# A change to a kernel

A Trainium2 kernel in raw Bass. Each change is traced through the code before it is run; then its result is given, and at the end why.

## The inputs

From the reference program:

~~~python
D_MODEL = 1024
BATCH = 1
SEQ = 256
DEPTH = 2
CTX_LEN = 256
GRID_W = 64
N_MOD = 9
D_FF = 2816
NORM_EPS = 1e-6
RWKV_HEAD = 64
D_RWKV = 3 * D_MODEL // 4
RWKV_HEADS = D_RWKV // RWKV_HEAD
DECAY_RANK = 64
ICLR_RANK = 64
GATE_RANK = 128
DECAY_SCALE = 0.606531
GN_EPS = 64e-5
D_FOURIER = D_MODEL // 4
FOURIER_GROUPS = 4
FOURIER_GROUP = D_FOURIER // FOURIER_GROUPS
D_A_IN = 3 * D_RWKV + DECAY_RANK + ICLR_RANK + GATE_RANK
D_EVEN_IN = D_A_IN + D_FOURIER
D_MIX_EVEN = D_RWKV + D_FOURIER
D_CONV = 3 * D_MODEL // 4
CONV_WIDTH = 31
POOL_WIDTHS = (2, 4, 8, 16)
D_POOL = D_MODEL // 4
POOL_GROUP = D_POOL // len(POOL_WIDTHS)
D_ODD_IN = 2 * D_CONV + D_POOL
D_MIX_ODD = D_CONV + D_POOL
HEAD_DIM = 64
ATTN_GROUPS = ((128, 1), (512, 4), (2048, 16))
N_GROUPS = len(ATTN_GROUPS)
HEADS_PER_GROUP = 6
N_ATTN_HEADS = N_GROUPS * HEADS_PER_GROUP
ATTN_WIDTH = N_ATTN_HEADS * HEAD_DIM
ATTN_OUT_WIDTH = HEADS_PER_GROUP * HEAD_DIM
NUM_BUCKETS = 32
MAX_DISTANCE = 2048
def setup_inputs(seed=0):
    out = dict(first_inputs(seed))
    for name, value in second_inputs(seed + 1).items():
        if name != "x":
            out[name + "_2"] = value
    return out
def setup_inputs(seed=0):
    import zlib
    import numpy as np
    out = dict(_drawn_inputs(seed))
    spreads = {}
    factors = {'ctx': 3.959,
     'c_ctx': 5.756,
     'e_k_k': 7.526,
     'e_gn_w': 7.342,
     'e_gn_b': 28.0,
     'o_conv_b': 8.0,
     'o_cnorm_g': 6.131,
     'o_pool_scale': 4.365,
     'rel_bias_2': 8.0,
     'b_in_2': 8.0}
    for name, (base, spread) in spreads.items():
        noise = np.random.default_rng([zlib.crc32(name.encode()), seed]).standard_normal(out[name].shape)
        drawn = base * np.exp(spread * noise) if base else spread * noise
        out[name] = __import__('jax').numpy.asarray(drawn.astype(out[name].dtype))
    for name, factor in factors.items():
        out[name] = (out[name] * factor).astype(out[name].dtype)
    return out
~~~

## The kernel

This version passes the check below. Parts that the changes do not touch are left out, as marked.

~~~python
from contextlib import ExitStack, contextmanager
import numpy as np
import concourse.bass as bass
from concourse import mybir
F32 = mybir.dt.float32
ALU = mybir.AluOpType
ACT = mybir.ActivationFunctionType
AX_X = mybir.AxisListType.X
P = 128
D = 1024
KD = D // P
SEQ = 256
DFF = 2816
KF = DFF // P
RW = 768
KR = RW // P
# ... lines 17 to 19 left out
CONVW = 31
POOLW = (2, 4, 8, 16)
LAT = SEQ // P
BOTH_TILES = range(6, 19)
HEADS = 6
GROUPS = ((128, 1), (512, 4), (2048, 16))
RET_H = 4
ALPHA = 4 ** 0.25
NEG = -1.0e30
RING = 4
SLOT = 2048
DOWN_SLOT = 11 * P
STREAM = []
ADA_TILES = 72
ADA_PAIRS = 2 * ADA_TILES // 2
ADA_RING = 8
ADA_FIRST = 8
ADA_ORDER = tuple(range(KD, 2 * KD)) + tuple(range(KD)) + tuple(range(2 * KD, 2 * ADA_TILES))
# ... lines 38 to 59 stand in the diff
    table, slot, group = {}, 0, 0
    for name, slots, per_group, cut, matrix, layer, col in STREAM:
        st = Stage()
        st.slots, st.per_group, st.cut, st.matrix, st.layer, st.col = slots, per_group, cut, matrix, layer, col
        st.first, st.group = slot, group
        table[name] = st
        slot, group = slot + slots, group + slots // per_group
    return table
ST = place_stages()
VEC = {}
# ... lines 70 to 74 left out
    VEC[_name] = (_at, _n)
    _at += _n
NVEC = _at
# ... lines 78 to 81 left out
    def step(self, name):
        engine = name.split(".")[0]
        assert name not in self.found, name
        self.count[engine] = self.count.get(engine, 0) + 1
        self.found[name] = [self.count[engine], 0]
        if engine in self.open:
            self.open[engine].append(name)
        return self.sems[engine], 1
    def past(self, name, i=0):
        if self.known is None:
            return self.sems[name.split(".")[0]], 1
        at, per = self.known[name]
        return self.sems[name.split(".")[0]], (at + per * i if per else at)
    @contextmanager
    def loop(self, eng, engine, turns):
        start = self.count.get(engine, 0)
        self.open[engine] = []
        with eng.Fori(0, turns) as i:
            yield i
        per = self.count.get(engine, 0) - start
        for name in self.open.pop(engine):
            self.found[name][1] = per
        self.count[engine] = start + per * turns
# ... lines 105 to 109 left out
        self.pos = (st.first + j) % RING
        self.turn = (st.first + j) // RING + i
        g = j // st.per_group
        self.group = st.group + g + (RING // st.per_group) * i
        self.par = (st.group + g) % 2
        self.opens = j % st.per_group == 0
        self.closes = j % st.per_group == st.per_group - 1
        self.half = j % st.per_group
        self.item = g + (RING // st.per_group) * i
def program(nc, A, known):
    S = Steps(known)
    step, past = S.step, S.past
    with ExitStack() as ctx:
        def sb(name, *shape):
            return ctx.enter_context(nc.sbuf_tensor(name, [P, *shape], F32))
        def sem(name):
            return ctx.enter_context(nc.semaphore(name))
        ring = sb("ring", RING, SLOT)
        h = sb("h", 2, KD, SEQ)
        y = sb("y", 2, KD, SEQ)
        vec = sb("vec", NVEC)
        mod = sb("mod", 2, NMOD, KD, 2)
        gain = sb("gain", 2, 3, KD, 2)
        gate = sb("gate", 2, 3, KD, 2)
        ones = sb("ones", P)
        blk = sb("blk", P)
        ident = sb("ident", P)
        rs = sb("rs", 2, SEQ)
        sg = sb("sg", 2, 2 * SEQ)
        arena_floats = 36500
        arena = sb("arena", arena_floats)
        ps = ctx.enter_context(nc.psum_tensor("ps", [P, 8, 512], F32))
        cursor = [0]
        def take(*shape):
            n = int(np.prod(shape))
            ap = arena[:, cursor[0]:cursor[0] + n]
            cursor[0] += n
            assert cursor[0] <= arena_floats, (cursor[0], shape)
            letters = "abcde"[:len(shape)]
            if len(shape) > 1:
                ap = ap.rearrange(f"p ({' '.join(letters)}) -> p {' '.join(letters)}",
                                  **dict(zip(letters[1:], shape[1:])))
            return ap
        def V(name, k=0, n=1):
            at = VEC[name][0]
            if isinstance(k, int):
                return vec[:, at + k:at + k + n]
            return vec[:, bass.ds(k + at, n)]
        for e in ("pe", "dve", "act", "pool"):
            S.sems[e] = sem(f"{e}_step")
        cond_in = sem("cond_in")
        ada_landed = [sem(f"ada{k}_landed") for k in range(ADA_RING)]
# ... lines 162 to 167 stand in the diff
        pool_in = sem("pool_params_in")
        two_in = sem("block_two_params_in")
        bias_out = sem("bias_out")
        strips_in = sem("strips_in")
        brow_in = sem("brow_in")
        out_done = sem("out_done")
        def slots(eng, engine, name, peel=False):
            st = ST[name]
            full, rest = divmod(st.slots, RING)
            begin = 0
            if peel or full == 1:
                for j in range(RING):
                    s = Slot(st, 0, j)
                    s.key = f"{name}_p{j}"
                    yield s
                begin = 1
            if full - begin > 0:
                with S.loop(eng, engine, full - begin) as i:
                    for j in range(RING):
                        s = Slot(st, i + begin, j)
                        s.i, s.key = i, f"{name}_{j}"
                        yield s
            for j in range(rest):
                s = Slot(st, full, j)
                s.i, s.key = 0, f"{name}_r{j}"
                yield s
        def slots_flat(name):
            st = ST[name]
            for j in range(st.slots):
                s = Slot(st, 0, 0)
                s.i, s.l, s.n, s.key = 0, j, st.first + j, f"{name}_u{j}"
                s.pos, s.turn = (st.first + j) % RING, (st.first + j) // RING
                g = j // st.per_group
                s.group, s.par, s.item = st.group + g, (st.group + g) % 2, g
# ... lines 202 to 207 stand in the diff
        z_f = take(2, SEQ)
        omu, hmu, omka = take(20), take(20), take(6)
        masks_at = cursor[0]
# ... lines 211 to 224 left out
        cursor[0] = big_at
# ... lines 226 to 252 left out
        cursor[0] = 0
        u_pad = take(KR, SEQ + CONVW - 1)
        u_acc = take(KR, SEQ)
        u_sq = take(KR, SEQ)
# ... lines 257 to 259 left out
        pool_at = cursor[0]
        band = take(4, 2, SEQ)
# ... lines 262 to 271 stand in the diff
        ada_products = take(2, D)
        cursor[0] = 0
# ... lines 274 to 286 left out
        cursor[0] = scratch_at
# ... lines 288 to 294 left out
        def tile_of(s, m, n=SEQ):
            return ps[:, s.par, m * SEQ:(m + 1) * SEQ] if n == SEQ else ps[:, 2 * s.par + m, 0:n]
# ... lines 297 to 321 left out
        def landed_by(name, s):
            return 16 * (s.turn + 1)
# ... lines 324 to 340 left out
        def _(pool):
# ... lines 342 to 361 left out
            for p in range(-1, UNITS):
# ... lines 363 to 368 left out
                if unit(p + 1):
                    if (p + 1) % 2 == 0 and p > 0:
                        pool.wait_ge(*past(f"pe.up{(p + 1) // 2}"))
                        pool.dma_start(ups, A["ups"][(p + 1) // 2 + 1]).then_inc(ups_in, 16)
                    elif p == -1:
                        pool.wait_ge(*past("pe.up0"))
                        pool.dma_start(ups, A["ups"][1]).then_inc(ups_in, 16)
# ... lines 376 to 378 left out
                    level_of(p + 1, 0)
                    if unit(p):
# ... lines 381 to 404 stand in the diff
            def linear(name, x, n, kts=KD, tiles=2, rows=P):
                st = ST[name]
                for s in slots(pe, "pe", name):
                    pe.wait_ge(landed[s.pos], landed_by(name, s))
                    if s.opens:
                        pe.wait_ge(psum_free, s.group + 1)
                    for m in range(tiles):
# ... lines 412 to 418 left out
                    last.then_inc(slots_used, 1)
            def linear_tok(name, x):
                for s in slots(pe, "pe", name):
# ... lines 422 to 427 left out
                    last.then_inc(slots_used, 1)
# ... lines 429 to 434 left out
            def norm(name, segs):
                sum_tiles(f"{name}_sum", [y[:, 0:segs, k, :] for k in range(KD)],
                          seg2(4)[:, 0:segs], lambda k: f"act.{name}_sq{k // 4}" if k % 4 == 0 else None)
                pe.wait_ge(*past(f"act.{name}_y"))
            def ffn(name, x, n):
                linear(name + "_gu", x, n)
# ... lines 441 to 446 stand in the diff
            pe.wait_ge(mats_in, 48)
            norm("n0", 2)
            ffn("f1_0", y2, 512)
            norm("n1", 2)
            for s in slots_flat("e_in"):
                pe.wait_ge(landed[s.pos], landed_by("e_in", s))
                pe.wait_ge(psum_free, s.group + 1)
                for m in range(2):
                    both = 2 * s.l + m in BOTH_TILES
# ... lines 456 to 459 left out
                last.then_inc(slots_used, 1)
            pe.wait_ge(psum_free, released("e_out"))
# ... lines 462 to 718 left out
            for p in range(-1, UNITS + 2):
                for lev in range(1, LEVELS):
# ... lines 721 to 725 left out
                    between(p, 2 * lev)
                if unit(p):
                    halves_x(p)
                between(p, 2 * LEVELS - 1)
                if unit(p):
                    halves_t(p)
                between(p, 2 * LEVELS)
# ... lines 733 to 746 stand in the diff
                              start=(k == 0), stop=(k == CONVW - 1))
                last.then_inc(*step(f"pe.conv{n}"))
            pe.wait_ge(pool_in, 16)
# ... lines 750 to 760 left out
            sum_tiles("cn_sum", [u_sq[:, k] for k in range(KR)], ps[:, 4, 0:SEQ],
                      lambda k: "act.cn_sq" if k == 0 else None)
            pe.wait_ge(*past("act.cn_y"))
# ... lines 764 to 770 stand in the diff
                .then_inc(*step("pe.dist"))
            for l in range(2):
                if l == 0:
                    pe.wait_ge(*past("act.n6_y"))
                linear(f"qk_a{l}", h1, SEQ)
                linear_tok(f"v_a{l}", h1)
                def half_slot(s, name, m, by_token):
                    if m == 0:
                        pe.wait_ge(landed[s.pos], landed_by(name, s))
                        pe.wait_ge(psum_free, s.group + 1)
# ... lines 781 to 884 left out
                linear(f"rp{l}", lambda k: g_r[:, k], SEQ, kts=16, tiles=1)
                pe.wait_ge(psum_free, released(f"out{l}"))
                linear(f"out{l}", y1, SEQ)
                def layer_norm(name):
                    sum_tiles(f"{name}_mean", [h[:, 0, k] for k in range(KD)], ps[:, 4, 0:SEQ], lambda k: None)
                    sum_tiles(f"{name}_var", [h[:, 0, k] for k in range(KD)], ps[:, 5, 0:SEQ],
                              lambda k: f"act.{name}_sq" if k == 0 else None)
# ... lines 892 to 899 stand in the diff
            f = nc.scalar.activation
            def norm(name, before, segs, l, idx, final=False):
                act.wait_ge(psum_free, released(before))
# ... lines 903 to 908 left out
                for k in range(KD):
                    if name == "n0":
                        act.wait_ge(*past(f"dve.ada_sum{ada_sum_of(ADA_FIRST + k)}"))
                    act.wait_ge(*past(f"dve.{name}_y{k}"))
                    if final:
                        last = f(h[:, 0, k], y[:, 0, k], ACT.Copy)
                    else:
                        for sgm in range(segs):
# ... lines 917 to 926 stand in the diff
            f(cond, cond, ACT.Silu).then_inc(*step("act.cond"))
            act.wait_ge(vec_in, 16)
            act.wait_ge(x_in, 16)
            norm("n0", "f1_0_gu", 2, 0, 0)
            for s in slots_flat("f1_0_gu"):
                act.wait_ge(slots_used, s.n + 1)
                f(sg[:, s.par], ps[:, 2 * s.par, :], ACT.Silu).then_inc(*step(f"act.{s.key}"))
            norm("n1", "e_in", 2, 0, 1)
            act.wait_ge(psum_free, released("e_out"))
# ... lines 936 to 938 left out
            for c in range(LAT):
                act.wait_ge(*past(f"pe.four_c{c}"))
                f(four[:, c].rearrange("p a b -> p (a b)"), ps[:, 4 + c, :], ACT.Copy).then_inc(*step(f"act.four_c{c}"))
            act.wait_ge(*past("pe.four_t"))
            f(y[:, 0, 6:8, :].rearrange("p a b -> p (a b)"), ps[:, 0, :], ACT.Copy).then_inc(*step("act.four_out"))
            flat = lambda ap: ap.rearrange("p h c t -> p (h c t)")
# ... lines 945 to 1039 left out
            for p in range(-1, UNITS + 2):
                for lev in range(1, LEVELS + 1):
# ... lines 1042 to 1050 left out
                    if lev == 5:
                        rhs_copy(p - 1, 3)
                        if unit(p):
# ... lines 1054 to 1062 stand in the diff
                f(sig_b[:, s.par], tile_of(s, 1), ACT.Sigmoid).then_inc(*step(f"act.{s.key}"))
            act.wait_ge(*past("pe.pool"))
            f(p_ch[0:64].rearrange("p a b -> p (a b)"), ps[0:64, 5:7, :].rearrange("p a b -> p (a b)"), ACT.Copy) \
# ... lines 1066 to 1068 left out
                .then_inc(*step("act.cn_sq"))
            act.wait_ge(*past("pe.cn_sum"))
            f(rs[:, 0], ps[:, 4, 0:SEQ], ACT.Sqrt, bias=V("eps6"), scale=1.0 / RW).then_inc(*step("act.cn_std"))
# ... lines 1072 to 1078 stand in the diff
            act.wait_ge(bias_out, 16)
            act.dma_start(strip, strips).then_inc(strips_in, 16)
            for l in range(2):
# ... lines 1082 to 1109 left out
                for i in range(HALVES + 1):
                    _, h_o, h_m, h_v, _, _ = retention_at(i)
                    if i and i % 2 == 0:
# ... lines 1113 to 1116 left out
                        else:
                            pair = gates[:, 2 * at - 16:2 * at - 14]
# ... lines 1119 to 1131 left out
                def layer_norm(name, which):
# ... lines 1133 to 1135 left out
                    f(rs[:, 0], ps[:, 5, 0:SEQ], ACT.Sqrt, bias=V("eps5"), scale=1.0 / D).then_inc(*step(f"act.{name}_std"))
                    for k in range(KD):
                        act.wait_ge(*past(f"dve.{name}_y{k}"))
                        last = f(h[:, 0, k], h[:, 0, k], ACT.Identity, bias=V("ln", (4 * l + 2 * which + 1) * KD + k))
                    last.then_inc(*step(f"act.{name}_y" if (l, which) != (1, 1) else "act.final"))
# ... lines 1141 to 1147 stand in the diff
            tt, ts, stt = nc.vector.tensor_tensor, nc.vector.tensor_scalar, nc.vector.scalar_tensor_tensor
            links = [0]
# ... lines 1150 to 1154 left out
            def norm(name, segs, gains):
                v.wait_ge(*past(f"act.{name}_std"))
                nc.vector.reciprocal(rs[:, 0:segs], rs[:, 0:segs]).then_inc(*step(f"dve.{name}_rstd"))
                v.wait_ge(*past(f"dve.{name}_rstd"))
                for k in range(KD):
# ... lines 1160 to 1171 stand in the diff
                        continue
                    v.wait_ge(slots_used, s.n + 1)
                    for m in range(tiles):
                        k = tiles * s.item + m
                        for sgm in range(segs):
                            at = (3 * l + which) * 2 * KD
                            hv = h[:, sgm, bass.ds(k, 1), :].rearrange("p a b -> p (a b)")
                            assert segs == 1
# ... lines 1180 to 1185 stand in the diff
            nc.vector.memset(rs[:], 0.0).then_inc(psum_free, 2)
            nc.vector.memset(mod[:], 0.0).then_inc(*step("dve.mod_zero"))
# ... lines 1188 to 1190 left out
            def adaln(count):
                for n in range(ada_at[0], min(ada_at[0] + count, 2 * ADA_TILES)):
                    l, col = divmod(ADA_ORDER[n], ADA_TILES)
# ... lines 1194 to 1445 left out
            for p in range(-1, UNITS + 2):
# ... lines 1447 to 1473 left out
                minus_u(before, 3)
                fill(p, 11)
                if own:
                    joined(p)
                chunk_out(before, 3)
# ... lines 1479 to 1490 stand in the diff
            for s in slots(v, "dve", "o_in"):
                v.wait_ge(*past(f"act.{s.key}", s.i))
                tt(u_pad[:, bass.ds(s.l, 1), 15:15 + SEQ].rearrange("p a b -> p (a b)"), tile_of(s, 0),
                   sig_b[:, s.par], ALU.mult).then_inc(psum_free, 1)
            for s in slots(v, "dve", "o_q"):
                v.wait_ge(slots_used, s.n + 1)
                nc.vector.tensor_copy(q_tok, tiles_of(s)).then_inc(psum_free, 1)
            v.wait_ge(psum_free, released("o_out"))
# ... lines 1499 to 1518 left out
            v.wait_ge(*past("dve.cn_rstd"))
            for k in range(KR):
# ... lines 1521 to 1529 stand in the diff
            def biased(name, dst, at):
                for s in slots(v, "dve", name):
                    v.wait_ge(slots_used, s.n + 1)
                    for m in range(2):
                        last = ts(dst[:, bass.ds(2 * s.l + m, 1), :], tiles_of(s)[:, m:m + 1],
                                  V("b_in", at + m + 2 * s.l), None, ALU.add)
                    last.then_inc(psum_free, 1)
            def biased_tok(name, dst, at):
                for s in slots(v, "dve", name):
                    v.wait_ge(slots_used, s.n + 1)
                    row = brow[:, bass.ds(at + 256 * s.l, 256)]
                    tt(dst[:, :, bass.ds(256 * s.l, 256)], tiles_of(s),
                       row.unsqueeze(1).to_broadcast([P, 2, 256]), ALU.add).then_inc(psum_free, 1)
            for l in range(2):
# ... lines 1544 to 1547 left out
                def score(n):
# ... lines 1549 to 1551 left out
                    src = ps[:, 2:4, :].rearrange("p a (g t) -> p (a g) t", t=SEQ)[:, 0:3, 0:width]
# ... lines 1553 to 1647 left out
                def add_scaled(name, tiles):
                    for s in slots(v, "dve", name):
                        if not s.closes:
                            continue
                        v.wait_ge(slots_used, s.n + 1)
                        hv = h[:, 0, bass.ds(tiles * s.item, tiles), :]
                        stt(hv, hv, ALPHA, tiles_of(s)[:, 0:tiles], ALU.mult, ALU.add) \
                            .then_inc(psum_free, 1)
                def layer_norm(name, which):
                    v.wait_ge(*past(f"pe.{name}_mean"))
                    stt(y[:, 0], ps[:, 4, 0:SEQ].unsqueeze(1).to_broadcast([P, KD, SEQ]), -1.0 / D, h[:, 0],
                        ALU.mult, ALU.add).then_inc(*step(f"dve.{name}_cen"))
# ... lines 1660 to 1662 left out
                    for k in range(KD):
                        stt(h[:, 0, k], y[:, 0, k], V("ln", (4 * l + 2 * which) * KD + k), rs[:, 0], ALU.mult, ALU.mult) \
# ... lines 1665 to 1675 stand in the diff
def _trace(nc, shapes, known):
    A = {k: nc.dram_tensor(f"in_{k}", s, F32, kind="ExternalInput").ap() for k, s in shapes.items()}
    A["out"] = nc.dram_tensor("out_0", (P, KD, SEQ), F32, kind="ExternalOutput").ap()
    A["scratch"] = nc.dram_tensor("dist_scratch", (18, P, 512), F32, kind="Internal").ap()
    return {name: tuple(at) for name, at in program(nc, A, known).found.items()}
def _constants():
# ... lines 1682 to 1692 left out
    pair = np.stack([np.stack([s < t, s <= t]), np.stack([s > t, s >= t])]).astype(float)
    reset = np.broadcast_to((np.arange(P) > 0).astype(float), (P, 4, P))
    own = np.concatenate([levels[:, :, 0:64, 0:64], levels[:, :, 64:, 64:]], 2)
    out["masks"] = np.concatenate([own.transpose(2, 0, 1, 3).reshape(P, -1), pair.transpose(2, 0, 1, 3).reshape(P, -1),
                                   reset.reshape(P, -1), np.tile(np.eye(64), (2, 1))], 1).astype(f)
# ... lines 1698 to 1702 left out
    half = P
# ... lines 1704 to 1726 left out
def _layout(x):
    f = np.float32
    tiles = lambda a: np.ascontiguousarray(np.asarray(a, f).reshape(-1, P).T)
    twice = lambda a: np.repeat(tiles(a), 2, 1)
    b_feat, b_rows = [], []
    for l in range(2):
        b = np.asarray(x["b_in_2"][l], f)
        at = np.cumsum([0, 1152, 1152, 1152, 1024, 1024, 2048, 2048, 1024, 1024])
# ... lines 1735 to 1738 left out
    cols = np.asarray(x["ada_w"], f).transpose(0, 2, 1).reshape(2 * ADA_TILES, P, D)[list(ADA_ORDER)]
    arrays["ada_t"] = cols.reshape(ADA_PAIRS, 2, P, D).transpose(0, 2, 1, 3)
    arrays["cond"] = np.concatenate([np.asarray(x["c"][0], f), np.asarray(x["c_ctx"], f)])[None]
    for name, n_slots, per_group, cut, matrix, layer, col in STREAM:
        w = np.asarray(x[matrix][layer], f)
        w = w.reshape(-1, P, w.shape[1])
        if cut == "cols" and name[:3] == "v_a":
            w = np.concatenate([w[:, :, col:col + 1152], np.zeros((KD, P, P), f)], 2)
            laid = w.reshape(KD, P, n_slots, 256).transpose(2, 1, 0, 3)
        elif cut == "cols":
            laid = w[:, :, col:col + 256 * n_slots].reshape(KD, P, n_slots, 256).transpose(2, 1, 0, 3)
        elif cut == "pair":
            other = w[:, :, col:] if isinstance(col, int) else np.asarray(x[col][layer], f).reshape(KD, P, -1)
            two = np.stack([a[:, :, 0:P * n_slots].reshape(KD, P, n_slots, P) for a in (w, other)])
# ... lines 1753 to 1758 stand in the diff
            laid = w.reshape(3, P, n_slots, 256).transpose(2, 1, 0, 3)
        arrays[f"w_{name}"] = laid.reshape(n_slots, P, SLOT_USED[cut])
    vec = np.zeros((P, NVEC), f)
    def put(name, a):
        at, n = VEC[name]
        vec[:, at:at + n] = a
# ... lines 1765 to 1774 left out
    put("ln", np.concatenate([tiles(x[n + "_2"][l]) for l in range(2) for n in ("ln1_g", "ln1_b", "ln2_g", "ln2_b")], 1))
# ... lines 1776 to 1779 left out
    both = np.stack([np.asarray(x["x"][0], f), np.asarray(x["ctx"][0], f)])
# ... lines 1781 to 1783 left out
        cols = slice(t * P, (t + 1) * P)
# ... lines 1785 to 1801 left out
    inputs = {k: np.asarray(v) for k, v in inputs.items()}
# ... lines 1803 to 1805 left out
    for _ in range(2):
# ... lines 1807 to 1811 left out
~~~

## The check

Each version is built for the chip and then run in the instruction-level simulator with its race detector on. The run must end, and the outputs must be finite and agree with the reference within bounds. A version can fail by a data race, a semaphore race, a deadlock, NaN or inf, wrong values, a read of memory that it has not written, or a refusal by the build. The simulator fills memory that was never written with NaN and refuses most reads of bytes that still belong to an earlier tile.

## Change 1, to the kernel above

~~~diff
--- before.py
+++ after.py
@@ -38,22 +38,26 @@
 ADA_GU, ADA_DOWN = 3, 4
 def _ffn(name, gate_up, up, down, l):
     return [(name + "_gu", 22, 1, "pair", gate_up, l, up), (name + "_down", 16, 2, "down", down, l, 0)]
+def _seven(name, gate_up, up, down, l):
+    return [(name + "_gu", 22, 1, "quarters", gate_up, l, up), (name + "_down", 12, 3, "quarters_down", down, l, 0)]
+SEVEN = ("f2_0", "f1_1", "f2_1", "fx_0", "fx_1")
 STREAM += _ffn("f1_0", "ffn1_w_gu", DFF, "ffn1_w_down", 0)
 STREAM += [("e_in", 11, 1, "cols", "e_w_in", 0, 0), ("e_out", 4, 1, "cols", "e_w_out", 0, 0)]
-STREAM += _ffn("f2_0", "ffn2_w_gu", DFF, "ffn2_w_down", 0) + _ffn("f1_1", "ffn1_w_gu", DFF, "ffn1_w_down", 1)
+STREAM += _seven("f2_0", "ffn2_w_gu", DFF, "ffn2_w_down", 0) + _seven("f1_1", "ffn1_w_gu", DFF, "ffn1_w_down", 1)
 STREAM += [("o_in", 6, 1, "pair", "o_w_in", 0, RW), ("o_q", 1, 1, "cols", "o_w_in", 0, 2 * RW),
            ("o_out", 4, 1, "cols", "o_w_out", 0, 0)]
-STREAM += _ffn("f2_1", "ffn2_w_gu", DFF, "ffn2_w_down", 1)
+STREAM += _seven("f2_1", "ffn2_w_gu", DFF, "ffn2_w_down", 1)
 for _l in range(2):
     STREAM += [(f"qk_a{_l}", 9, 1, "cols", "w_in_2", _l, 0), (f"v_a{_l}", 5, 1, "cols", "w_in_2", _l, 2304),
                (f"qk_r{_l}", 8, 1, "cols", "w_in_2", _l, 3456), (f"v_r{_l}", 8, 1, "cols", "w_in_2", _l, 5504),
                (f"g_r{_l}", 8, 1, "cols", "w_in_2", _l, 7552), (f"gate{_l}", 8, 1, "cols", "w_in_2", _l, 9600),
                (f"ap{_l}", 4, 1, "flat", "w_attn_proj_2", _l, 0), (f"rp{_l}", 8, 1, "tall", "w_ret_proj_2", _l, 0),
                (f"out{_l}", 4, 1, "cols", "w_out_2", _l, 0)]
-    STREAM += _ffn(f"fx_{_l}", "w_ffn_gate_2", "w_ffn_up_2", "w_ffn_down_2", _l)
+    STREAM += _seven(f"fx_{_l}", "w_ffn_gate_2", "w_ffn_up_2", "w_ffn_down_2", _l)
 WEIGHTS = ("ffn1_w_gu", "ffn1_w_down", "ffn2_w_gu", "ffn2_w_down", "e_w_in", "e_w_out", "o_w_in", "o_w_out",
            "w_in_2", "w_attn_proj_2", "w_ret_proj_2", "w_out_2", "w_ffn_gate_2", "w_ffn_up_2", "w_ffn_down_2")
-SLOT_USED = {"cols": SLOT, "pair": SLOT, "down": DOWN_SLOT, "tall": SLOT, "flat": 3 * 256}
+SLOT_USED = {"cols": SLOT, "pair": SLOT, "down": DOWN_SLOT, "tall": SLOT, "flat": 3 * 256, "quarters": SLOT,
+             "quarters_down": SLOT}
 class Stage:
     pass
 def place_stages():
@@ -162,6 +166,7 @@
         landed = [sem(f"slot{k}_landed") for k in range(RING)]
         slots_used = sem("slots_used")
         psum_free = sem("psum_free")
+        pool_summed, dve_summed = sem("pool_weights_summed"), sem("dve_weights_summed")
         vec_in, x_in, mats_in = sem("vec_in"), sem("x_in"), sem("mats_in")
         even_in = sem("even_params_in")
         ups_in = sem("ups_in")
@@ -202,6 +207,16 @@
                 s.opens, s.half = j % st.per_group == 0, j % st.per_group
                 s.closes = s.half == st.per_group - 1
                 yield s
+        def hidden_tile(l):
+            return l // 2 + 11 * (l % 2)
+        def pairs_of(s, name):
+            return (4, 0) if name.endswith("_gu") else (min(4, 11 - 4 * s.half), 4 * s.half)
+        def quarter(s, i, n=4):
+            return ring[:, s.pos, 512 * i:512 * i + n * P]
+        def summed_at(s, name):
+            return 34 * SEVEN.index(name.rsplit("_", 1)[0]) + (22 if name.endswith("_down") else 0) + s.l + 1
+        def seven_slots(name):
+            return [(s, name + part) for part in ("_gu", "_down") for s in slots_flat(name + part)]
         def released(name):
             return ST[name].group + 2
         z_a = take(20, 2 * SEQ)
@@ -262,10 +277,15 @@
         pool_w = take(4, P)
         pool_params = arena[:, pool_at:cursor[0]]
         CONV_PE = KR // 2
-        cursor[0] = KF * 512
+        cursor[0] = arena_floats - CONV_PE * CONVW * P
         taps = take(CONV_PE * CONVW, P)
         hid = arena[:, 0:KF * 512].rearrange("p (k s t) -> p k s t", k=KF, s=2)
         hid1 = arena[:, 0:KF * SEQ].rearrange("p (k s t) -> p k s t", k=KF, s=1)
+        cursor[0] = KF * SEQ
+        hid_sums = take(4, KF // 2, P)
+        in_sums = take(4, 4, P)
+        w_sums = take(RING, 4, 512)
+        quads = take(2, 8, P)
         cursor[0] = KF * 512
         ada_ring = take(ADA_RING, 2, D)
         cond = take(2, D)
@@ -381,24 +401,41 @@
                         pool.wait_ge(*past(f"pe.x{p}_{LEVELS - 1}"))
                     level_of(p + 1, 1)
             pool.wait_ge(ups_in, 16 * (KR + 1))
-            pool.wait_ge(psum_free, released("f1_1_gu"))
+            def weight_sums(name):
+                for s, stage in seven_slots(name):
+                    n = pairs_of(s, stage)[0]
+                    both, less, rest = (w_sums[:, s.pos, i, 0:n * P] for i in (0, 1, 3))
+                    pool.wait_ge(landed[s.pos], landed_by(stage, s))
+                    nc.gpsimd.tensor_tensor(both, quarter(s, 2, n), quarter(s, 3, n), ALU.add) \
+                        .then_inc(*step(f"pool.both_{s.key}"))
+                    pool.wait_ge(*past(f"pool.both_{s.key}"))
+                    nc.gpsimd.tensor_tensor(less, both, quarter(s, 0, n), ALU.subtract) \
+                        .then_inc(*step(f"pool.less_{s.key}"))
+                    pool.wait_ge(*past(f"pool.less_{s.key}"))
+                    nc.gpsimd.tensor_tensor(rest, quarter(s, 1, n), less, ALU.subtract).then_inc(pool_summed, 1)
+            pool.wait_ge(*past(f"dve.mixed{KR - 1}"))
+            at = VEC["conv_w"][0] + (KR - CONV_PE) * CONVW
+            with S.loop(pool, "pool", CONV_PE * CONVW // 3) as i:
+                nc.gpsimd.tensor_tensor(taps[:, bass.ds(3 * i, 3)], ident[:].unsqueeze(1).to_broadcast([P, 3, P]),
+                                        vec[:, bass.ds(3 * i + at, 3)].unsqueeze(2).to_broadcast([P, 3, P]), ALU.mult) \
+                    .then_inc(*step("pool.tap"))
+            weight_sums("f2_0")
+            weight_sums("f1_1")
+            pool.wait_ge(psum_free, released("o_in"))
+            pool.dma_start(pool_params, A["pool_params"]).then_inc(pool_in, 16)
+            pool.wait_ge(psum_free, released("f2_1_gu"))
             pool.dma_start(rope, A["rope"]).then_inc(two_in, 16)
             pool.dma_start(decay, A["decay"]).then_inc(two_in, 16)
             pool.dma_start(sc_sb[0:32, 0, 0:512], A["onehot"]).then_inc(two_in, 16)
             pool.dma_start(sc_sb[0:32, 0, 512:530], A["rel_bias"]).then_inc(two_in, 16)
             pool.dma_start(sc_sb[0:18, 1, 0:512], A["distmask"]).then_inc(two_in, 16)
-            at = VEC["conv_w"][0] + (KR - CONV_PE) * CONVW
-            nc.gpsimd.tensor_tensor(taps[:, 0], ident[:], vec[:, at:at + 1].to_broadcast([P, P]), ALU.mult)
-            with S.loop(pool, "pool", CONV_PE * CONVW - 1) as i:
-                nc.gpsimd.tensor_tensor(taps[:, bass.ds(i + 1, 1)].rearrange("p a b -> p (a b)"), ident[:],
-                                        vec[:, bass.ds(i + (at + 1), 1)].to_broadcast([P, P]), ALU.mult) \
-                    .then_inc(*step("pool.tap"))
-            pool.wait_ge(psum_free, released("o_in"))
-            pool.dma_start(pool_params, A["pool_params"]).then_inc(pool_in, 16)
+            weight_sums("f2_1")
             for l in range(2):
                 if l:
                     pool.wait_ge(psum_free, released("g_r0"))
                 pool.dma_start(brow, A["brow"][l:l + 1, :].to_broadcast([P, 3328])).then_inc(brow_in, 16)
+                pool.wait_ge(psum_free, released(f"out{l}"))
+                weight_sums(f"fx_{l}")
         @block.tensor
         def _(pe):
             mm = nc.tensor.matmul
@@ -441,6 +478,40 @@
                 pe.wait_ge(psum_free, released(name + "_down"))
                 hx = (lambda k: hid[:, k]) if n == 512 else (lambda k: hid1[:, k, 0])
                 linear(name + "_down", hx, n, kts=11, tiles=1)
+            REGION = {1: 0, 2: 1, 6: 2, 7: 3, 4: 4, 5: 5, 3: 6}
+            def seven(name, src):
+                for s, stage in seven_slots(name):
+                    down = stage.endswith("_down")
+                    pairs, base = pairs_of(s, stage)
+                    tile = (lambda k: hid1[:, k, 0]) if down else src
+                    far = KF // 2 if down else 4
+                    sums = hid_sums if down else in_sums
+                    early, late = slice(0, P), slice(P, SEQ)
+                    weights = {1: quarter(s, 0), 2: quarter(s, 1), 4: quarter(s, 3), 5: w_sums[:, s.pos, 0],
+                               6: w_sums[:, s.pos, 1], 7: w_sums[:, s.pos, 2], 3: w_sums[:, s.pos, 3]}
+                    inputs = {1: lambda j: tile(j)[:, early], 2: lambda j: tile(far + j)[:, early],
+                              3: lambda j: tile(far + j)[:, late], 5: lambda j: sums[:, 0, j], 6: lambda j: sums[:, 1, j],
+                              7: lambda j: sums[:, 2, j], 4: lambda j: sums[:, 3, j]}
+                    pe.wait_ge(landed[s.pos], landed_by(stage, s))
+                    if s.opens:
+                        pe.wait_ge(psum_free, s.group + 1)
+                    if down and s.group == ST[stage].group:
+                        pe.wait_ge(*past(f"dve.{name}_hid{base + pairs - 1}"))
+                    for number in (1, 2, 5, 7, 6, 3, 4):
+                        if number == 5:
+                            pe.wait_ge(pool_summed, summed_at(s, stage))
+                            pe.wait_ge(dve_summed, summed_at(s, stage))
+                        if not down and s.l == 0 and number > 3:
+                            pe.wait_ge(*past(f"dve.{name}_in{number}"))
+                        at = REGION[number]
+                        out = ps[:, 2 * s.par + at // 4, at % 4 * P:(at % 4 + 1) * P]
+                        for j in range(pairs):
+                            last = mm(out, weights[number][:, j * P:(j + 1) * P], inputs[number](base + j),
+                                      start=(s.opens and j == 0 and number in (1, 5)), stop=(s.closes and j == pairs - 1),
+                                      skip_group_check=True)
+                        if down and s.closes and number == 6:
+                            last.then_inc(*step(f"pe.{s.key}_{number}"))
+                    last.then_inc(slots_used, 1)
             y2 = lambda k: y[:, :, k, :]
             y1 = lambda k: y[:, 0, k, :]
             h1 = lambda k: h[:, 0, k, :]
@@ -733,14 +804,14 @@
             pe.wait_ge(*past(f"dve.mixed{KR - 1}"))
             linear("e_out", y1, SEQ)
             norm("n2", 1)
-            ffn("f2_0", y1, SEQ)
+            seven("f2_0", y1)
             norm("n3", 1)
-            ffn("f1_1", y1, SEQ)
+            seven("f1_1", y1)
             norm("n4", 1)
             linear("o_in", y1, SEQ)
             linear_tok("o_q", y1)
             pe.wait_ge(psum_free, released("o_out"))
-            pe.wait_ge(*past("pool.tap", CONV_PE * CONVW - 2))
+            pe.wait_ge(*past("pool.tap", CONV_PE * CONVW // 3 - 1))
             for n in range(CONV_PE):
                 for k in range(CONVW):
                     last = mm(ps[:, CONV_BANKS[n], 0:SEQ], taps[:, n * CONVW + k], u_pad[:, KR - CONV_PE + n, k:k + SEQ],
@@ -764,7 +835,7 @@
             pe.wait_ge(*past("dve.pool_y"))
             linear("o_out", y1, SEQ)
             norm("n5", 1)
-            ffn("f2_1", y1, SEQ)
+            seven("f2_1", y1)
             norm("n6", 1)
             pe.wait_ge(two_in, 80)
             mm(ps[0:18, 5, :], sc_sb[0:32, 0, 512:530], sc_sb[0:32, 0, 0:512], start=True, stop=True) \
@@ -892,8 +963,8 @@
                     pe.wait_ge(*past(f"act.{name}_y"))
                 pe.wait_ge(psum_free, released(f"fx_{l}_gu"))
                 layer_norm(f"ln{l}0")
-                ffn(f"fx_{l}", h1, SEQ)
-                pe.wait_ge(psum_free, ST[f"fx_{l}_down"].group + 8 + 2)
+                seven(f"fx_{l}", h1)
+                pe.wait_ge(psum_free, ST[f"fx_{l}_down"].group + 4 + 2)
                 layer_norm(f"ln{l}1")
         @block.scalar
         def _(act):
@@ -917,10 +988,19 @@
                             last = f(y[:, sgm, k], y[:, sgm, k], ACT.Identity,
                                      bias=mod[:, l, 3 * idx, k, sgm:sgm + 1])
                 last.then_inc(*step(f"act.{name}_y"))
-            def gate_up(name, n):
-                for s in slots(act, "act", name + "_gu"):
-                    act.wait_ge(slots_used, s.n + 1)
-                    f(sg[:, s.par, 0:n], tile_of(s, 0, n), ACT.Silu).then_inc(*step(f"act.{s.key}"))
+            def seven(name):
+                for s, stage in seven_slots(name):
+                    if stage.endswith("_gu"):
+                        act.wait_ge(slots_used, s.n + 1)
+                    elif s.closes:
+                        act.wait_ge(*past(f"pe.{s.key}_6"))
+                    else:
+                        continue
+                    f(quads[:, s.par, 7], ps[:, 2 * s.par, 0:P], ACT.Copy).then_inc(*step(f"act.{s.key}_one"))
+                    if stage.endswith("_gu"):
+                        act.wait_ge(*past(f"dve.{s.key}_gate"))
+                        f(sg[:, s.par, 0:SEQ], quads[:, s.par, 2:4].rearrange("p a t -> p (a t)"), ACT.Silu) \
+                            .then_inc(*step(f"act.{s.key}"))
             for n, mat in enumerate((ones, blk, ident)):
                 act.dma_start(mat[:], A["mats"][n]).then_inc(mats_in, 16)
             act.wait_ge(cond_in, 16)
@@ -1054,9 +1134,9 @@
                             own_blocks(p)
                     fill(p, 2 * lev)
             norm("n2", "f2_0_gu", 1, 0, 2)
-            gate_up("f2_0", SEQ)
+            seven("f2_0")
             norm("n3", "f1_1_gu", 1, 1, 0)
-            gate_up("f1_1", SEQ)
+            seven("f1_1")
             norm("n4", "o_in", 1, 1, 1)
             for s in slots(act, "act", "o_in"):
                 act.wait_ge(slots_used, s.n + 1)
@@ -1072,7 +1152,7 @@
             act.wait_ge(*past("dve.cn_y"))
             f(y[:, 0, 0:KR, :], u_acc, ACT.Silu).then_inc(*step("act.cn_y"))
             norm("n5", "f2_1_gu", 1, 1, 2)
-            gate_up("f2_1", SEQ)
+            seven("f2_1")
             norm("n6", "qk_a0", 1, 0, 0, final=True)
             act.wait_ge(*past("dve.dist_bias"))
             act.dma_start(A["scratch"], dist_bias[0:18].unsqueeze(1).to_broadcast([18, P, 512])).then_inc(bias_out, 16)
@@ -1141,7 +1221,7 @@
                     if (l, which) == (1, 1):
                         f(rs[:, 1, 0:1], V("eps5"), ACT.Copy).then_inc(*step(f"act.{name}_y"))
                 layer_norm(f"ln{l}0", 0)
-                gate_up(f"fx_{l}", SEQ)
+                seven(f"fx_{l}")
                 layer_norm(f"ln{l}1", 1)
         @block.vector
         def _(v):
@@ -1160,12 +1240,88 @@
                     for sgm in range(segs):
                         last = stt(y[:, sgm, k], h[:, sgm, k], gains(k, sgm), rs[:, sgm], ALU.mult, ALU.mult)
                     last.then_inc(*step(f"dve.{name}_y{k}"))
-            def gate_up(name, n):
-                hx = hid if n == 512 else hid1
-                for s in slots(v, "dve", name + "_gu"):
-                    v.wait_ge(*past(f"act.{s.key}", s.i))
-                    out = hx[:, bass.ds(s.l, 1)].rearrange("p k s t -> p (k s t)")
-                    tt(out, sg[:, s.par, 0:n], tile_of(s, 1, n), ALU.mult).then_inc(psum_free, 1)
+            def own_sum(s, stage):
+                n = pairs_of(s, stage)[0]
+                v.wait_ge(landed[s.pos], landed_by(stage, s))
+                tt(w_sums[:, s.pos, 2, 0:n * P], quarter(s, 0, n), quarter(s, 2, n), ALU.subtract).then_inc(dve_summed, 1)
+            def first_own_sums(name):
+                for s, stage in seven_slots(name)[0:2]:
+                    own_sum(s, stage)
+            def input_sums(name, src):
+                first, second = src[:, 0:4], src[:, 4:8]
+                v.wait_ge(*past(f"act.{name[1]}_y"))
+                tt(in_sums[:, 0], first[:, :, P:], first[:, :, 0:P], ALU.subtract).then_inc(*step(f"dve.{name[0]}_in5"))
+                tt(in_sums[:, 2], second[:, :, P:], first[:, :, P:], ALU.subtract).then_inc(*step(f"dve.{name[0]}_in7"))
+                v.wait_ge(*past(f"dve.{name[0]}_in5"))
+                tt(in_sums[:, 1], second[:, :, P:], in_sums[:, 0], ALU.subtract).then_inc(*step(f"dve.{name[0]}_in6"))
+                v.wait_ge(*past(f"dve.{name[0]}_in6"))
+                tt(in_sums[:, 3], second[:, :, 0:P], in_sums[:, 1], ALU.subtract).then_inc(*step(f"dve.{name[0]}_in4"))
+            def joined_tiles(s, used, closing, between=()):
+                banks = ps[:, 2 * s.par:2 * s.par + 2, :].rearrange("p a b -> p (a b)").rearrange("p (a t) -> p a t", t=P)
+                quad = quads[:, s.par]
+                extra = list(between) + [lambda: None] * (3 - len(between))
+                v.wait_ge(*past(f"act.{s.key}_one"))
+                tt(quad[:, 2:5:2], quad[:, 7:8].to_broadcast([P, 2, P]), banks[:, 1:3], ALU.add) \
+                    .then_inc(*step(f"dve.{s.key}_one"))
+                extra[0]()
+                v.wait_ge(*past(f"dve.{s.key}_one"))
+                tt(quad[:, 5], quad[:, 4], banks[:, 3], ALU.add).then_inc(*step(f"dve.{s.key}_two"))
+                v.wait_ge(*used)
+                tt(quad[:, 6], quad[:, 4], banks[:, 5], ALU.add).then_inc(*step(f"dve.{s.key}_three"))
+                extra[1]()
+                v.wait_ge(*past(f"dve.{s.key}_three"))
+                tt(quad[:, 3], quad[:, 6], banks[:, 6], ALU.add).then_inc(*step(f"dve.{s.key}_gate"))
+                v.wait_ge(*past(f"dve.{s.key}_two"))
+                tt(quad[:, 0:2], quad[:, 5:6].to_broadcast([P, 2, P]), banks[:, 4:6], ALU.add).then_inc(*closing())
+                extra[2]()
+            def seven(name, src, normed, finish):
+                input_sums((name, normed), src)
+                todo = seven_slots(name)
+                gu = [s for s, stage in todo if stage.endswith("_gu")]
+                def hidden(s):
+                    v.wait_ge(*past(f"act.{s.key}"))
+                    v.wait_ge(psum_free, s.group + 3)
+                    tt(hid1[:, hidden_tile(s.l), 0], sg[:, s.par, 0:SEQ], quads[:, s.par, 0:2].rearrange("p a t -> p (a t)"),
+                       ALU.mult).then_inc(*step(f"dve.{s.key}_hid"))
+                def pair_sums(s, n):
+                    j = s.l // 2
+                    near, far = hid1[:, j, 0], hid1[:, j + 11, 0]
+                    if n == 0:
+                        v.wait_ge(*past(f"dve.{s.key}_hid"))
+                        tt(hid_sums[:, 0, j], near[:, P:], near[:, 0:P], ALU.subtract)
+                        tt(hid_sums[:, 2, j], far[:, P:], near[:, P:], ALU.subtract).then_inc(*step(f"dve.{name}_hid_a{j}"))
+                    elif n == 1:
+                        v.wait_ge(*past(f"dve.{name}_hid_a{j}"))
+                        tt(hid_sums[:, 1, j], far[:, P:], hid_sums[:, 0, j], ALU.subtract) \
+                            .then_inc(*step(f"dve.{name}_hid_b{j}"))
+                    else:
+                        v.wait_ge(*past(f"dve.{name}_hid_b{j}"))
+                        tt(hid_sums[:, 3, j], far[:, 0:P], hid_sums[:, 1, j], ALU.subtract).then_inc(*step(f"dve.{name}_hid{j}"))
+                for n, (s, stage) in enumerate(todo):
+                    ahead = todo[n + 2] if n + 2 < len(todo) else None
+                    if s in gu:
+                        before = gu[s.l - 1] if s.l else None
+                        ends_pair = before is not None and before.l % 2 == 1
+                        def first(before=before, ends_pair=ends_pair, ahead=ahead):
+                            own_sum(*ahead)
+                            if before is not None:
+                                hidden(before)
+                            if ends_pair:
+                                pair_sums(before, 0)
+                        rest = [(lambda part=part, before=before: pair_sums(before, part)) for part in (1, 2)] if ends_pair else []
+                        joined_tiles(s, (slots_used, s.n + 1), lambda: (psum_free, 1), [first] + rest)
+                        if s is gu[-1]:
+                            hidden(s)
+                            for part in range(3):
+                                pair_sums(s, part)
+                        continue
+                    if ahead is not None:
+                        own_sum(*ahead)
+                    if s.closes:
+                        joined_tiles(s, (slots_used, s.n + 1), lambda: step(f"dve.{s.key}_second"))
+                        v.wait_ge(*past(f"dve.{s.key}_second"))
+                        v.wait_ge(*past(f"dve.{s.key}_gate"))
+                        finish(s.item, quads[:, s.par, 0:4].rearrange("p (m a) t -> p m (a t)", m=2))
             def add_gated(name, segs, l, which, tiles):
                 for s in slots(v, "dve", name):
                     if not s.closes:
@@ -1180,6 +1336,16 @@
                             last = stt(hv, tile_of(s, m),
                                        gate_f[:, bass.ds(at + 2 * k + sgm, 1)], hv, ALU.mult, ALU.add)
                     last.then_inc(psum_free, 1)
+            def gated(l, which):
+                def finish(item, tiles):
+                    for m in (0, 1):
+                        k = 2 * item + m
+                        last = stt(h[:, 0, k], tiles[:, m], gate[:, l, which, k, 0:1], h[:, 0, k], ALU.mult, ALU.add)
+                    last.then_inc(psum_free, 1)
+                return finish
+            def scaled_sum(item, tiles):
+                hv = h[:, 0, 2 * item:2 * item + 2, :]
+                stt(hv, hv, ALPHA, tiles, ALU.mult, ALU.add).then_inc(psum_free, 1)
             gate_f = gate[:].rearrange("p a b c d -> p (a b c d)")
             mod_f = mod[:].rearrange("p a b c d -> p (a b c d)")
             v.wait_ge(vec_in, 16)
@@ -1479,12 +1645,13 @@
                 fill(p, 12)
             v.wait_ge(*past(f"dve.mixed{KR - 1}"))
             add_gated("e_out", 1, 0, 1, 2)
+            v.wait_ge(ups_in, 16 * (KR + 1))
+            first_own_sums("f2_0")
             norm("n2", 1, gains(0, 2))
-            gate_up("f2_0", SEQ)
-            add_gated("f2_0_down", 1, 0, 2, 1)
+            seven("f2_0", y[:, 0], "n2", gated(0, 2))
+            first_own_sums("f1_1")
             norm("n3", 1, gains(1, 0))
-            gate_up("f1_1", SEQ)
-            add_gated("f1_1_down", 1, 1, 0, 1)
+            seven("f1_1", y[:, 0], "n3", gated(1, 0))
             nc.vector.memset(u_pad[:, :, 0:15], 0.0)
             nc.vector.memset(u_pad[:, :, 15 + SEQ:], 0.0)
             norm("n4", 1, gains(1, 1))
@@ -1521,9 +1688,9 @@
                 last = stt(u_acc[:, k], u_acc[:, k], V("cnorm_g", k), rs[:, 0], ALU.mult, ALU.mult)
             last.then_inc(*step("dve.cn_y"))
             add_gated("o_out", 1, 1, 1, 2)
+            first_own_sums("f2_1")
             norm("n5", 1, gains(1, 2))
-            gate_up("f2_1", SEQ)
-            add_gated("f2_1_down", 1, 1, 2, 1)
+            seven("f2_1", y[:, 0], "n5", gated(1, 2))
             norm("n6", 1, lambda k, sgm: V("final_g", k))
             v.wait_ge(*past("pe.dist"))
             tt(dist_bias[0:18], ps[0:18, 5, :], sc_sb[0:18, 1, 0:512], ALU.add).then_inc(*step("dve.dist_bias"))
@@ -1665,11 +1832,10 @@
                             .then_inc(*step(f"dve.{name}_y{k}"))
                 add_scaled(f"out{l}", 2)
                 v.wait_ge(psum_free, released(f"fx_{l}_gu"))
+                first_own_sums(f"fx_{l}")
                 layer_norm(f"ln{l}0", 0)
-                gate_up(f"fx_{l}", SEQ)
-                v.wait_ge(*past(f"act.ln{l}0_y"))
-                add_scaled(f"fx_{l}_down", 1)
-                v.wait_ge(psum_free, ST[f"fx_{l}_down"].group + 8 + 2)
+                seven(f"fx_{l}", h[:, 0], f"ln{l}0", scaled_sum)
+                v.wait_ge(psum_free, ST[f"fx_{l}_down"].group + 4 + 2)
                 layer_norm(f"ln{l}1", 1)
     return S
 _OUT = (D, SEQ)
@@ -1753,6 +1919,14 @@
             laid = two.transpose(3, 2, 1, 0, 4)
         elif cut == "down":
             laid = w.reshape(2, 11, P, KD, P).transpose(3, 0, 2, 1, 4)
+        elif cut == "quarters":
+            other = w[:, :, col:] if isinstance(col, int) else np.asarray(x[col][layer], f).reshape(KD, P, -1)
+            two = np.stack([a[:, :, 0:P * n_slots].reshape(2, 4, P, n_slots, P) for a in (w, other)])
+            laid = two[:, :, :, :, [i // 2 + 11 * (i % 2) for i in range(n_slots)]].transpose(4, 3, 0, 1, 2, 5)
+        elif cut == "quarters_down":
+            two = np.zeros((2, 12, P, D // 256, 2, P), f)
+            two[:, 0:11] = w.reshape(2, 11, P, D // 256, 2, P)
+            laid = two.reshape(2, 3, 4, P, D // 256, 2, P)[:, :, :, :, :, ::-1].transpose(4, 1, 3, 5, 0, 2, 6)
         elif cut == "tall":
             laid = w.reshape(16, P, KD, P).transpose(2, 1, 0, 3)
         else:
~~~

### Trace

1. Hunks in order.
- STREAM: five FFNs become 22 "quarters" slots plus 12 "quarters_down" slots, three per group.
- Semaphores `pool_summed` and `dve_summed` are new, as are the slot helpers.
- Arena: `taps` moves to the end; `hid_sums`, `in_sums`, `w_sums` and `quads` are new.
- Pool: taps are built earlier, three per trip; `weight_sums` is added; the block-two DMAs move later.
- PE: `seven` replaces `ffn` for five stages; the conv wait and final group count change.
- ACT: `seven` replaces `gate_up`.
- DVE: input sums, weight sums, joins, hidden tiles and finishes.
- Host: two weight layouts.

2. Arena. `cursor[0] = KF * SEQ` is 5632. `hid_sums` (4·11·128) ends at 11264, `in_sums` (4·4·128) at 13312, `w_sums` (4·4·512) at 21504, `quads` at 23552. `taps` needs 93·128 = 11904 and starts at 36500−11904 = 24596. These do not overlap. `hid1` ends at 5632.

3. Are the products right? "quarters" transposes to (slot, P, matrix, K half, 4, P), so quarters 0..3 are gate/first, gate/second, up/first, up/second: A11, A12, A21, A22. Pool gives both = A21+A22, less = both−A11, rest = A12−less. DVE gives A11−A21. Inputs: in5 = B12−B11, in6 = B22−in5, in7 = B22−B12, in4 = B21−in6. Products pair M1=A11B11, M2=A12B21, M3=rest·B22, M4=A22·in4, M5=both·in5, M6=less·in6, M7=(A11−A21)·in7.

4. Joins. `REGION` places M1, M2, M6, M7 in the first bank, and M4, M5, M3 at 4, 5, 6. `quad[:, 2:5:2]` gets M1+M2 (gate early) and M1+M6. quad5 = quad4+M7; quad6 = quad4+M5; quad3 = quad6+M3 (gate late); quad0 and quad1 = quad5+M4 and quad5+M5 (up early, late). The signs match Winograd's form, M4 holding the negated input sum. Silu reads 2:4 and hidden reads 0:2, as required.

5. Down layout. Only `pairs_of` = 4, 4, 3 pairs are multiplied, so the twelfth padded tile is never used. The output pair is reversed by `::-1`, making the first matrix tile 2i+1; thus quads 0:2 hold tile 2i, and `finish` with m=0 uses k=2i. `hidden_tile`: slots 0, 1, 2, 21 give tiles 0, 11, 1, 21, which agrees with the host permutation and with `far = KF // 2`.

6. PSUM bits. Order is 1, 2, 5, 7, 6, 3, 4, with start only on numbers 1 and 5, j == 0, when `s.opens`. Number 1 is first in its bank and 5 first in the other. The Trainium skill's PSUM page says `first_mm` clears the bits of the whole bank and later groups on disjoint columns then overwrite. Numbers 2, 6, 7 and 3, 4 rely on exactly that. In down slots two and three no start occurs, so they accumulate.

7. Could an evacuation collide with PE? In gate/up ACT waits `slots_used`, incremented by the final matmul. In down ACT waits `pe.{key}_6`: at that point 1, 2, 7, 6 have finished and PE writes only 3 and 4 in the second bank. DVE reads banks[1:3] and [3], all first bank, then `v.wait_ge(*used)` before index 5. ACT's copy precedes DVE through `_one`. The question closes. Each DVE join has one PSUM input, so operands are legal.

8. Reuse of ring and `w_sums`. PE waits `pool_summed` and `dve_summed` at number 5; the increment of `slots_used` is later, so refill follows both readers. A new write of `w_sums[pos]` waits `landed` for the next turn, which follows that refill. The loader itself is left out. Counts: f2_0 gives 1..34, f1_1 begins at 35, fx_1 ends at 170; DVE issues 0, 1, then n+2, always in order.

9. Deadlock? At trip 0 DVE waits slot 0's `act_one`; PE slot 0 needs sums already issued and `in5..in4`, issued before the loop. Inside trip 0 `own_sum` issues slot 2. At trip 1 hidden(0) needs act silu(0), which needs gate(0), done in trip 0. At trip 2 hidden(1) finishes pair 0. Trip 21 runs hidden(20), then hidden(21) and pair 10. PE's first down slots wait hid3, hid7, hid10, all issued before DVE's down trips. ACT runs one(l), silu(l), one(l+1), matching DVE's order. No cycle is left.

10. Read-after-write on DVE. The Trainium skill warns that DVE's drain does not protect it. quad4 readers wait `_one`; quad3 waits `_three`; quad0:2 waits `_two`; hidden waits `s.group + 3`, since psum_free starts at 2 and this group's own increment gives group+3. `pair_sums` waits hid, a, b in turn. `finish` waits `_second` and `_gate`.

11. Reuse of `quads` and `sg`. ACT's copy for l+2 follows PE, which waited `psum_free` of l, after DVE read quad 7. Silu(l+2) waits gate(l+2), which follows hidden(l) in DVE's queue at trip l+1. Both are ordered.

12. Group numbers. 12//3 = 4 groups; `ST[...].group + 4 + 2` agrees. The slot offsets remain generic through `st.first`, and rotating stages use (first+j)%4.

13. Taps. 93//3 = 31 trips; index 30 is the last and PE waits `// 3 - 1` = 30. They are written after `dve.mixed5` and `ups_in`, and f2_0 never reaches 24596. Whether every ACT or PE reader of the even-layer scratch precedes mixed5 rests on left-out lines.

14. Moved DMAs. rope, decay and sc_sb now follow released("f2_1_gu"), so conv has consumed taps; PE still waits `two_in` 80 afterwards. Their addresses are left out. Previously they were loaded while taps occupied 11264..23168, which suggests, without proving, that they lie higher; `quads` ends at 23552. `brow` and `strip` addresses are also unseen, and they matter in fx_0.

15. First writes of sums. f2_0: DVE follows e_out and `ups_in`. f2_1: Pool waits all earlier groups; DVE follows o_out's add. fx: Pool waits released(out), after rp has consumed `g_r`; DVE waits released(fx_gu). h is overwritten by `scaled_sum` only in down, after PE's and DVE's input reads. pool_params waits released("o_in"), after f1_1's last finish.

16. Weighing. No printed line fails. The riskiest new access is PE reading `w_sums` while Pool and DVE fill it; `pe.wait_ge(pool_summed, ...)` and its twin close it. The residual risk is an unseen block-two array inside 5632..23552, a race or wrong values. The forecast is a pass.

Verdict before the run: it passes the check (chance of passing: 77 in 100).

### Result

The version passed the check. It also gave the right result on a Trainium2 chip.

## Why change 1 passed

A near version failed with a data race:

~~~text
RaceCondition: Single-core race (core 0)
WRITE(arena) without proper synchronization with prior op WRITE(arena) that updates ups_in to 112, but this WRITE only waited on ups_in >= 96. The prior op is SDMA packets on SWDGE queue 0 (qPoolDynamic) engines 0,1,2,3,4,5,6,7,8,9,10,11,12,13,14,15 (#82 on engine 0).
Prior Instruction I-1648 :  PL DMACopy wait:S[pe_step]>=370 out=[dt.float32@arena_set+12654:[[36500, 128], [1, 640]]] in=[dt.float32@in_ups_set+491520:[[640, 128], [1, 640]]] queue=qPoolDynamic mode=Copy oob_is_err=True cce_op=AluOpType.bypass single_packet=False ant_dge_precooked=False  update:S[ups_in]+=16
[cut]
~~~

From that version to this one:

~~~diff
--- before.py
+++ after.py
@@ -1273,5 +1273,5 @@
                 tt(quad[:, 3], quad[:, 6], banks[:, 6], ALU.add).then_inc(*step(f"dve.{s.key}_gate"))
                 v.wait_ge(*past(f"dve.{s.key}_two"))
-                tt(quad[:, 0:2], quad[:, 5:6].to_broadcast([P, 2, P]), banks[:, 4:6], ALU.add).then_inc(*closing)
+                tt(quad[:, 0:2], quad[:, 5:6].to_broadcast([P, 2, P]), banks[:, 4:6], ALU.add).then_inc(*closing())
                 extra[2]()
             def seven(name, src, normed, finish):
@@ -1310,5 +1310,5 @@
                                 pair_sums(before, 0)
                         rest = [(lambda part=part, before=before: pair_sums(before, part)) for part in (1, 2)] if ends_pair else []
-                        joined_tiles(s, (slots_used, s.n + 1), (psum_free, 1), [first] + rest)
+                        joined_tiles(s, (slots_used, s.n + 1), lambda: (psum_free, 1), [first] + rest)
                         if s is gu[-1]:
                             hidden(s)
@@ -1319,5 +1319,5 @@
                         own_sum(*ahead)
                     if s.closes:
-                        joined_tiles(s, (slots_used, s.n + 1), step(f"dve.{s.key}_second"))
+                        joined_tiles(s, (slots_used, s.n + 1), lambda: step(f"dve.{s.key}_second"))
                         v.wait_ge(*past(f"dve.{s.key}_second"))
                         v.wait_ge(*past(f"dve.{s.key}_gate"))
@@ -1646,4 +1646,5 @@
             v.wait_ge(*past(f"dve.mixed{KR - 1}"))
             add_gated("e_out", 1, 0, 1, 2)
+            v.wait_ge(ups_in, 16 * (KR + 1))
             first_own_sums("f2_0")
             norm("n2", 1, gains(0, 2))
~~~

The likeliest place to break is reuse of arena floats that the `ups` loads still write.

In the near run, the message gives the last such DMA as 640 floats at offset 12654, so 12654 to 13293, from source offset 491520, which is 6·128·640: the seventh load. It raises `ups_in` to 112.

The new `in_sums` covers 11264 to 13311. `in_sums[:, 2]` is 12288 to 12799 and `in_sums[:, 3]` is 12800 to 13311, so both overlap the load. The message cuts off the later writer; likely it is the DVE subtraction into `in_sums[:, 2]`, the first of the four in issue order that overlaps. That writer had waited only `ups_in >= 96`, six loads.

Of the lines that differ, the one that bears on this race is `v.wait_ge(ups_in, 16 * (KR + 1))`, or 112, placed on DVE before `first_own_sums("f2_0")` and so before `input_sums`. The other three make `closing` a call, so that `step(f"dve.{s.key}_second")` is counted after the join's earlier steps and not before them; this is a separate repair that the message does not report. Pool holds the same wait, which orders Pool's own writes and not DVE's input sums, which wait on nothing that Pool does after it.

The rule comes from the message and the Trainium skill's DMA page: only the full count shows that the data landed, here 7·16 on one shared semaphore.

The trace in hindsight. Step 15 touched the deciding line with "DVE follows e_out and `ups_in`", but it did not say which bytes were at stake, and step 16 ranked PE's reads of `w_sums` as the riskiest access. So the real risk was closed only in passing. 

Recounted and right: `in_sums` ends at 13312, `taps` starts at 24596, 31 tap trips, 34 sums per stage and 170 in all.

Steps 8, 13 and 14 rested partly on left-out lines: the weight loader, the even-layer scratch readers and the block-two addresses. The simulator pass settles those doubts for the checker; the reported chip run shows a right result there, not the absence of every race.

To carry over. When a change gives an engine its first writes into arena bytes that earlier DMAs filled, check that this engine itself, or a chain it waits on, has waited the full count of the last of those DMAs; another engine's wait does not order it.
